# A change to a kernel

A Trainium2 kernel in Tile. Each change is traced through the code before it is run; then its result is given, and at the end why.

## The inputs

From the reference program:

~~~python
D_MODEL = 1024
BATCH = 1
SEQ = 1024
DEPTH = 2
N_MIXERS = 2
CONV_WIDTH = 3
HEAD_DIM = 64
N_Q_HEADS = D_MODEL // HEAD_DIM
N_KV_HEADS = 4
GROUP = N_Q_HEADS // N_KV_HEADS
WINDOW = 128
BLOCK = 128
D_FF = ((8 * D_MODEL // 3 + 255) // 256) * 256
QKV_WIDTH = (N_Q_HEADS + 2 * N_KV_HEADS) * HEAD_DIM
N_CONV_LAYERS = (DEPTH + 1) // 2
N_ATTN_LAYERS = DEPTH // 2
EPS = 1e-6
kernel_name = "hybrid_shortconv_swa_sink_alibi_swiglu"
_drawn_inputs = setup_inputs
def setup_inputs(seed: int = 0) -> dict:
    key = jax.random.key(seed)
    ks = jax.random.split(key, 14)
    f32 = jnp.float32
    d = D_MODEL
    def w(k, shape, fan_in):
        return jax.random.normal(k, shape, f32) * (fan_in ** -0.5)
    return {
        "x": jax.random.normal(ks[0], (BATCH, SEQ, d), f32),
        "conv_w_in": w(ks[1], (N_CONV_LAYERS, d, 3 * d), d),
        "conv_w": w(ks[2], (N_CONV_LAYERS, CONV_WIDTH, d), CONV_WIDTH),
        "conv_w_out": w(ks[3], (N_CONV_LAYERS, d, d), d),
        "attn_w_qkv": w(ks[4], (N_ATTN_LAYERS, d, QKV_WIDTH), d),
        "attn_q_gain": 1.0 + 0.05 * jax.random.normal(ks[5], (N_ATTN_LAYERS, HEAD_DIM), f32),
        "attn_k_gain": 1.0 + 0.05 * jax.random.normal(ks[6], (N_ATTN_LAYERS, HEAD_DIM), f32),
        "attn_sinks": 0.5 * jax.random.normal(ks[7], (N_ATTN_LAYERS, N_Q_HEADS), f32),
        "attn_w_o": w(ks[8], (N_ATTN_LAYERS, N_Q_HEADS * HEAD_DIM, d), N_Q_HEADS * HEAD_DIM),
        "norm_mixer": 1.0 + 0.05 * jax.random.normal(ks[9], (DEPTH, d), f32),
        "norm_ffn": 1.0 + 0.05 * jax.random.normal(ks[10], (DEPTH, d), f32),
        "ffn_w_gate_up": w(ks[11], (DEPTH, d, 2 * D_FF), d),
        "ffn_w_down": w(ks[12], (DEPTH, D_FF, d), D_FF),
    }
def setup_inputs(seed=0):
    import zlib
    import numpy as np
    out = dict(_drawn_inputs(seed))
    spreads = {}
    factors = {'attn_q_gain': 6.288, 'attn_k_gain': 6.275, 'attn_sinks': 200.0}
    for name, (base, spread) in spreads.items():
        noise = np.random.default_rng([zlib.crc32(name.encode()), seed]).standard_normal(out[name].shape)
        drawn = base * np.exp(spread * noise) if base else spread * noise
        out[name] = __import__('jax').numpy.asarray(drawn.astype(out[name].dtype))
    for name, factor in factors.items():
        out[name] = (out[name] * factor).astype(out[name].dtype)
    return out
~~~

## The kernel

This version passes the check below. Parts that the changes do not touch are left out, as marked.

~~~python
import heapq
from collections import deque
from contextlib import ExitStack
from types import SimpleNamespace
import concourse.bass as bass
import concourse.tile as tile
from concourse import mybir
from concourse._compat import with_exitstack
F32 = mybir.dt.float32
F32R = mybir.dt.float32r
AF = mybir.ActivationFunctionType
ALU = mybir.AluOpType
P = 128
D = 1024
T = 1024
NK = D // P
NB = T // P
HD = 64
NH = 16
DFF = 2816
NF = DFF // P
# ... lines 22 to 24 left out
NKV = 4
# ... lines 26 to 40 left out
GROUP = 4
# ... lines 42 to 48 left out
def trunk_kernel(ctx: ExitStack, tc: tile.TileContext, xT, small, table, w_in, w_out, w_kv, w_q, w_o, w_gu, w_dn, out):
    nc = tc.nc
    sb = ctx.enter_context(tc.tile_pool(name="sb", bufs=1))
# ... lines 52 to 55 left out
    def slot(tag, shape=(P, D), dtype=F32, bufs=1):
        uid[0] += 1
        return sb.tile(list(shape), dtype, tag=tag, name=f"{tag}_{uid[0]}", bufs=bufs)
# ... lines 59 to 61 left out
    def open_ends():
# ... lines 63 to 66 left out
        ends["pool"] = ends["stack"].enter_context(
            tc.tile_pool(name=f"pe{uid[0]}", bufs=1, space=bass.MemoryType.PSUM)
# ... lines 69 to 72 left out
    def bank(tag):
# ... lines 74 to 77 left out
        if tag in ("acc0", "acc1"):
            return ends["pool"].tile([P, 512], F32, tag=tag, name=f"{tag}_{uid[0]}", bufs=1)
        return pm.tile([P, 512], F32, tag=tag, name=f"{tag}_{uid[0]}", bufs=1)
    def plain(ap):
        return ap.bitcast(F32)
    class Weights:
        def __init__(self, tags=None):
            self.tags = tags
            self.raw = slot(tags[0]) if tags else slot("WR", bufs=2)
            self.hi = self.lo = None
        def alloc(self):
            if self.tags:
                self.hi, self.lo = (slot(t, dtype=F32R) for t in self.tags[1:])
                return
            self.hi = slot("WH", dtype=F32R, bufs=2)
            self.lo = slot("WL", dtype=F32R, bufs=2)
        def load(self, src, k0, n):
            c = slice(k0 * P, (k0 + n) * P)
            nc.sync.dma_start(self.raw[:, c].rearrange("p (k c) -> p k c", c=P), src)
        def load_pairs(self, src, k0, n):
            c = slice(k0 * P, (k0 + n) * P)
            p = slice(k0 // 2 * P, (k0 + n + 1) // 2 * P)
# ... lines 100 to 103 left out
        def split(self, k0, n, hi_eng, lo_eng):
            c = slice(k0 * P, (k0 + n) * P)
            if self.hi is None:
                self.alloc()
            if hi_eng is act:
                act.copy(self.hi[:, c], self.raw[:, c])
            else:
                hi_eng.tensor_copy(self.hi[:, c], self.raw[:, c])
            lo_eng.tensor_tensor(self.lo[:, c], self.raw[:, c], plain(self.hi)[:, c], ALU.subtract)
    def load_w(src, n, hi_eng=act, lo_eng=dve):
        w = Weights()
        w.load(src, 0, n)
        w.split(0, n, hi_eng, lo_eng)
        return w
    SPARE = ("P0", "P1")
    class Acc:
        def __init__(self, tags=("acc", "acc")):
            self.parts = [(bank(tags[h]), slice(h * 512, h * 512 + 512)) for h in range(len(tags))]
        def half(self, h):
            return self.parts[h][0]
    def product_step(ps, w, xs, k, first, last):
        wh = w.hi[:, k * P : (k + 1) * P]
        wl = w.lo[:, k * P : (k + 1) * P]
        for j in (0, 1):
            for h in (0, 1):
                c = slice(h * 512, h * 512 + 512)
                pe.matmul(ps.half(h), wh, xs[:, j, c], start=first and j == 0, stop=False)
            yield
        for h in (0, 1):
            c = slice(h * 512, h * 512 + 512)
# ... lines 134 to 139 left out
    def product_by_halves(ps, w, operands, n, chunk):
        i = 0
        for k0 in range(0, n, chunk):
            for h in (0, 1):
                c = slice(h * 512, h * 512 + 512)
                if k0 == 0:
                    ps.parts.append((bank("acc"), c))
                for k in range(k0, k0 + chunk):
                    kc = slice(k * P, (k + 1) * P)
                    for j, (wp, xp) in enumerate(((w.hi, 0), (w.hi, 1), (w.lo, 0))):
# ... lines 150 to 169 left out
    for tag in ("WR", "WH", "WL"):
        slot(tag, bufs=2)
# ... lines 172 to 181 left out
    def finish_x(stage, m, first, hi_eng=act, ss_eng=pool, parts=1):
# ... lines 183 to 187 left out
        cs = [slice(i * D // parts, (i + 1) * D // parts) for i in range(parts)]
        for c in cs:
            if hi_eng is act:
# ... lines 191 to 193 left out
        for c in cs:
            dve.scalar_tensor_tensor(xs[:, 1, c], X[m][:, c], g, plain(xs[:, 0, c]), ALU.mult, ALU.subtract)
# ... lines 196 to 198 left out
        else:
            sq = slot(("G2", "G11")[m % 2])
            act.activation(sq, X[m], AF.Square)
            ss_eng.tensor_tensor(state["ss"], state["ss"], sq, ALU.add)
    def rsqrt(y, m, shape):
        t = slot("rs_t", shape, bufs=2)
# ... lines 205 to 208 left out
        dve.tensor_scalar(t, t, -0.5, 1.5, ALU.mult, ALU.add)
        dve.tensor_tensor(y, y, t, ALU.mult)
    def token_r():
        r = slot("r", (P, NB))
        m = slot("rs_m", (P, NB))
        for h in range(2):
            c = slice(h * 4, h * 4 + 4)
# ... lines 216 to 219 left out
    def token_mean(h, m):
# ... lines 221 to 224 left out
        dve.tensor_scalar(m, ps[:, 0:4], 1.0 / D, EPS, ALU.mult, ALU.add)
    def token_r_rows():
        ss = state["ss"]
        one = slot("s0", (P, P), F32R)
        dve.memset(plain(one), 1.0)
        hi, lo = slot("G3", dtype=F32R), slot("G4", dtype=F32R)
        m, t, rb = slot("G2"), slot("G5"), slot("G0")
        for h in range(2):
            c = slice(h * 512, h * 512 + 512)
            act.copy(hi[:, c], ss[:, c])
            dve.tensor_tensor(lo[:, c], ss[:, c], plain(hi)[:, c], ALU.subtract)
            ps = bank(("P2", "P3")[h])
            pe.matmul(ps, one, hi[:, c], start=True, stop=False)
            pe.matmul(ps, one, lo[:, c], start=False, stop=True)
            dve.tensor_scalar(m[:, c], ps, 1.0 / D, EPS, ALU.mult, ALU.add)
# ... lines 240 to 243 left out
            dve.scalar_tensor_tensor(rb[:, c], t[:, c], 1.5, rb[:, c], ALU.add, ALU.mult)
        return rb
    def add_x(m, ps):
        for src, c in ps.parts:
            dve.tensor_tensor(X[m][:, c], src, X[m][:, c], ALU.add)
# ... lines 249 to 256 left out
    def conv_layer():
# ... lines 258 to 263 left out
        def load_parts(k, n):
            load_b(k, n)
            wx.load_pairs(w_in[2 * NK], k, n)
            wc.load_pairs(w_in[NK], k, n)
        def load_x(k, c=slice(0, D)):
# ... lines 269 to 271 left out
        dve.memset(plain(zero), 0.0)
# ... lines 273 to 275 left out
        load_x(0, slice(0, 512))
        load_b(0, 1)
        load_x(0, slice(512, D))
# ... lines 279 to 281 left out
        load_parts(1, 1)
        for k in range(NK):
            if 0 < k < NK - 1:
                load_x(k + 1)
                if k % 2:
                    load_parts(k + 1, 2)
            if k == 4:
                nc.sync.dma_start(cst[:, C_SINK:], small[:, C_SINK:])
            if k < 2 or k % 2 == 0:
                n = 1 if k < 2 else 2
                for w in (wb, wx, wc):
                    w.split(k, n, act, dve)
# ... lines 294 to 300 left out
        for k in range(0, NK, 2):
            wc1.split(k, 2, act, dve)
        line = Line()
        at = line.at
        line.end = -2 * 18 * MM
# ... lines 306 to 310 left out
        def mean():
# ... lines 312 to 316 left out
            dve.tensor_scalar(r["m"], ps[:, 0:NB], 1.0 / D, EPS, ALU.mult, ALU.add)
# ... lines 318 to 348 left out
        in_sums = [tc.dram_tile((4, P, 4 * P), F32, name=f"s0_{u}") for u in range(GROUP)]
        for u in range(GROUP):
            it = {}
            at(-30.0 + u, load_pair, it, f"A{2 + u}", *sources(u))
            at((-9.0, -5.5, 3.5, 6.0)[u], sums_in_place, it, 0, 4)
            at((-6.4, -2.9, 6.1, 8.6)[u], store_sums, it, in_sums[u])
        kept = {name: tc.dram_tile((P, T), F32, name=f"in_{name}") for name in ("b0", "x0", "c0", "c1")}
# ... lines 356 to 369 left out
        def t_sum(out_, a, b):
            dve.tensor_tensor(out_(), a(), b(), ALU.subtract)
        def part(p, odd, h):
            return lambda: X[2 * p + odd][:, halves[h]]
        def t2(p):
            def get():
                if p // 2 not in T2:
                    T2[p // 2] = slot("WL", (P, 2, HALF), bufs=2)
# ... lines 378 to 412 left out
        def taps(j, h, u_of, t):
# ... lines 414 to 419 left out
            def add(s):
                a = max(c.start, s)
                y = Y[j][:, a : c.stop]
                dve.scalar_tensor_tensor(y, u_of()[:, a - s : c.stop - s], w[2 - s], y, ALU.mult, ALU.add)
            at(t, first)
            at(t + 0.8, add, 1)
            at(t + 0.85, add, 2)
# ... lines 427 to 429 left out
        def unit_product(u, k, tag, direct):
# ... lines 431 to 450 left out
            def add(x):
                dve.tensor_tensor(x(), get(), x(), ALU.add)
            s3 = lambda: units[u, "s3"]
            flat = lambda: units[u, "sa"]
            def c22():
                dve.tensor_tensor(s3(), units[u, "b"], s3(), ALU.add)
            if k == 0:
                def f():
                    units[u, "sa"] = slot(sa_tags[u])
                    act.copy(sa(0), get())
                at(t + 0.05, f)
            if k == 1:
                at(t + 0.05, add, lambda: sa(0))
                if kind == "cc" and direct:
                    at(t + 0.8, gate, j, 0, lambda: sa(0))
            if k == 2:
                if direct:
                    at(t + 0.05, lambda: act.copy(sa(1), get()))
                else:
                    at(t + 0.05, add, lambda: sa(1))
            if k == 3 and direct:
                def f():
                    units[u, "s3"] = slot(f"s{u % 2}", (P, HALF))
                    act.copy(s3(), get())
# ... lines 475 to 478 left out
            if k == 3 and not direct:
                at(t + 0.05, add, s3)
                if kind == "bx":
                    at(t + 0.8, lambda: dve.tensor_tensor(sa(1), s3(), sa(1), ALU.mult))
            if k == 5 and not direct:
                def f():
                    if u in (2, 3):
                        units[u, "s3"] = X[2 * u - 2 - 2 * (u == 2)][:, lo_half]
                    else:
                        units[u, "s3"] = slot(f"s{u % 2}", (P, HALF))
                    act.copy(s3(), get())
                at(t + 0.05, f)
                at(t + 0.1, add, lambda: sa(1))
            if k == 6 and not direct:
                at(t + 0.05, lambda: act.copy(sa(1), get()))
            if k == 6 and direct:
                at(t + 0.05, add, lambda: sa(1))
# ... lines 496 to 518 left out
        def unit_weights(u, t):
            it = {}
            srcs = sources(u)
            def load1():
                units[u, "w1"] = slot("WR", (P, 2, 4 * P), bufs=2)
                nc.sync.dma_start(units[u, "w1"], srcs[0])
            def load2():
                units[u, "w2"] = slot("WH", (P, 2, 4 * P), bufs=2)
                nc.sync.dma_start(units[u, "w2"], srcs[1])
            def first():
                a, b = (slot("WL", (P, 2, 4 * P), bufs=2) for _ in range(2))
# ... lines 530 to 556 left out
        def back(name, tag, t):
            def load():
                R[name] = slot(tag)
                nc.sync.dma_start(R[name], kept[name])
            def mult(h):
                dve.tensor_tensor(R[name][:, halves[h]], R[name][:, halves[h]], rows[h], ALU.mult)
            at(t, load)
# ... lines 564 to 569 left out
        back("x0", "X0", t + 41.0)
# ... lines 571 to 578 left out
        def split_z(j, tag, h, t):
            it = {}
            def hi():
                if z[j] is None:
                    z[j] = pair_slot(tag)
                it["steps"] = split_steps(z[j][:, 0, halves[h]], z[j][:, 1, halves[h]], Y[j][:, halves[h]])
                it["steps"][0]()
            at(t, hi)
            at(t + 0.7, lambda: it["steps"][1]())
        def load_again(m, t):
            def load():
                X[m] = slot(f"X{m}")
                load_x(m)
            at(t, load)
# ... lines 593 to 618 left out
            line=line,
            lead_in=lead_in,
            slots=(
                ("XS0", "XS1"),
                ("XS2", "XS3"),
                ("XS4", "XS5"),
                ("A0", "A1"),
                ("XS6", "XS7"),
                ("A2", "A3"),
                ("A4", "A5"),
            ),
        )
        return line, mixer
    xres = [tc.dram_tile((P, T), F32, name=f"xres{m}") for m in range(NK)]
# ... lines 633 to 638 stand in the diff
        def __init__(self):
            self.end = 0.0
            self.parts = []
            self.heap = []
            self.n = 0
        def at(self, t, f, *args):
            self.n += 1
            heapq.heappush(self.heap, (t, self.n, f, args))
        def work(self, n, f, *args):
            self.parts.append((self.end, f, args))
            self.end += n * MM
        def until(self, t):
            while self.heap and self.heap[0][0] <= t + 1e-6:
                _, _, f, args = heapq.heappop(self.heap)
# ... lines 653 to 658 left out
    def sums_of(a11, a12, a21, a22, s2, s3, s1, s4):
        return [
            lambda: dve.tensor_tensor(s3, a11, a21, ALU.subtract),
            lambda: dve.tensor_tensor(s2, a22, s3, ALU.subtract),
            lambda: dve.tensor_tensor(s4, a12, s2, ALU.subtract),
            lambda: dve.tensor_tensor(s1, a21, a22, ALU.add),
        ]
    def weight_sums(dst, w1, w2, j0, n, raw_tag, sum_tag, line=None, t=0.0):
        c = slice(j0 * P, (j0 + n) * P)
        it = {}
        def load():
            raw = slot(raw_tag, (P, 2, 2, 2 * P), bufs=2 if raw_tag == "WL" else 1)[:, :, :, 0 : n * P]
            nc.sync.dma_start(raw[:, 0], w1[:, :, c])
            nc.sync.dma_start(raw[:, 1], w2[:, :, c])
            it["raw"] = raw
        def add():
            raw = it["raw"]
            s = it["s"] = slot(sum_tag, (P, 4, 2 * P), bufs=2 if sum_tag == "WL" else 1)[:, :, 0 : n * P]
            for f in sums_of(raw[:, 0, 0], raw[:, 0, 1], raw[:, 1, 0], raw[:, 1, 1], s[:, 3], s[:, 0], s[:, 2], s[:, 1]):
                f()
        def store():
            nc.gpsimd.dma_start(dst[:, :, c].rearrange("s p c -> p s c"), it["s"])
        if line is None:
            load()
            add()
            store()
        else:
            line.at(t, load)
            line.at(t + 7.0, add)
            line.at(t + 9.5, store)
    def load_pair(it, tag, w1, w2):
        it["raw"] = slot(tag, (P, 2, 2, 4 * P))
        for i, w in enumerate((w1, w2)):
            nc.sync.dma_start(it["raw"][:, i], w)
    def sums_in_place(it, i=0, n=2):
        raw = it["raw"]
        a11, a12, a21, a22 = raw[:, 0, 0], raw[:, 0, 1], raw[:, 1, 0], raw[:, 1, 1]
        for o, a, b, op in (
            (a11, a11, a21, ALU.subtract),
            (a21, a21, a22, ALU.add),
            (a22, a22, a11, ALU.subtract),
            (a12, a12, a22, ALU.subtract),
        )[i : i + n]:
            dve.tensor_tensor(o, a, b, op)
    def store_sums(it, dst):
        nc.gpsimd.dma_start(dst.rearrange("s p c -> p s c"), it["raw"].rearrange("p w e c -> p (w e) c"))
    def split_steps(out_hi, out_lo, raw, lo_eng=dve):
        return (
            lambda: act.copy(out_hi, raw),
            lambda: lo_eng.tensor_tensor(out_lo, raw, plain(out_hi), ALU.subtract),
        )
    def scheme(line, ring_tags):
        at = line.at
        units = {}
        def rooms(tags):
            out_ = []
            for tag in tags:
                if tag in ("WH", "WL"):
                    out_.append(lambda tag=tag: (slot(tag, (P, 2, 4 * P), F32R, bufs=2), tag))
# ... lines 718 to 730 left out
        def load_raw(it, src, n):
            raw = slot(("WR", "WH")[raws["n"] % 2], (P, 4 * P), bufs=2)[:, 0 : n * P]
# ... lines 733 to 735 left out
        def split_granule(it, raw_of, n, room, t, lo_eng=dve):
            def hi():
                w, it["tag"] = room()
                it["w"] = w
                raw = raw_of()
                it["steps"] = split_steps(w[:, 0, 0 : n * P], w[:, 1, 0 : n * P], raw, lo_eng)
                it["steps"][0]()
            at(t, hi)
            at(t + 0.8, lambda: it["steps"][1]())
        def granule_work(it, n, ops_of, j, bank_of, start, stop, cut=1):
            for e in range(n):
                last = stop and e == n - 1
                def three(e=e, last=last):
# ... lines 749 to 751 left out
                    c = slice(e * P, (e + 1) * P)
                    parts = cut if last else 1
                    for i in range(parts):
                        q = slice(i * HALF // parts, (i + 1) * HALF // parts)
# ... lines 756 to 759 left out
        def ring_granule(n, ops_of, j, bank_of, start, stop, src=None, raw_of=None, room=None, split=True, lo_eng=dve, cut=1):
            it = {}
            t = line.end
            if src is not None:
                at(t - LEAD - 7.0, load_raw, it, src, n)
                raw_of = lambda: it["raw"]
            if split:
                split_granule(it, raw_of, n, room or ring_room, t - LEAD, lo_eng)
            granule_work(it, n, ops_of, j, bank_of, start, stop, cut)
            if split and room is None:
# ... lines 770 to 777 left out
        return SimpleNamespace(
# ... lines 779 to 788 left out
    def operands_of(line, slots):
        B = {k: [] for k in range(KINDS)}
        def put(k, p, src, t, lo_eng=dve):
            it = {}
            def hi():
                if not B[k]:
                    B[k] = [slot(tag, (P, 2, 2, HALF), F32R) for tag in slots[k]]
                o = B[k][p // 2][:, p % 2]
                it["steps"] = split_steps(o[:, 0, :], o[:, 1, :], src(), lo_eng)
                it["steps"][0]()
            line.at(t, hi)
            line.at(t + 0.9, lambda: it["steps"][1]())
        return B, put
    def channel_mixer(layer, next_stage, src_of, operands, raw_tags, extra_tags, slots, line, lead_in):
        at = line.at
        n_op = NK
        tail = n_op * 3 * MM
        unit = 12 * MM
        tools = scheme(line, [f"G{(3 + i) % RING}" for i in range(RING)])
        units, rooms, ring, ring_room = tools.units, tools.rooms, tools.ring, tools.ring_room
        load_raw, split_granule, granule_work = tools.load_raw, tools.split_granule, tools.granule_work
# ... lines 810 to 835 stand in the diff
            c = slice(h * HALF, h * HALF + HALF)
            if (h, m) not in tails:
                tag = ("P0", "P2", "P1")[m % 3] if layer and h == 0 else "acc"
                tails[h, m] = tail_weights(h, m, line.end), bank_at(("tail", h, m), "x", tag)
            w, get = tails[h, m]
            for k in ks:
                def three(k=k):
                    hi, lo = w()
                    xs = operands[k]
                    ps = get()
                    kc = slice(k * P, (k + 1) * P)
                    pe.matmul(ps, hi[:, kc], xs[:, 0, c], start=k == 0, stop=False, skip_group_check=True)
                    pe.matmul(ps, hi[:, kc], xs[:, 1, c], start=False, stop=False, skip_group_check=True)
                    pe.matmul(ps, lo[:, kc], xs[:, 0, c], start=False, stop=k == n_op - 1, skip_group_check=True)
                line.work(3, three)
        def tail_item(h, m, k0=0):
            c = slice(h * HALF, h * HALF + HALF)
            tail_part(h, m, range(k0, n_op))
            get = tails[h, m][1]
            t = line.end
            def square():
                if layer and h == 0 and m == 0:
                    units["sq"] = slot("A2", (P, 3, HALF))
                if m == 0:
                    state["ss", h] = units["sq"][:, 2] if layer and h == 0 else slot(f"s{h}", (P, HALF))
                    act.activation(state["ss", h], X[m][:, c], AF.Square)
                else:
                    if layer and h == 0:
# ... lines 864 to 867 left out
            at(t + 0.05, lambda: dve.tensor_tensor(X[m][:, c], get(), X[m][:, c], ALU.add))
            at(t + 0.8, square)
            at(t + 0.9, lambda: nc.gpsimd.dma_start(xres[m][:, c], X[m][:, c]))
            if m:
                at(t + 1.6, lambda: dve.tensor_tensor(state["ss", h], state["ss", h], units["sq", h, m], ALU.add))
        B, put = operands_of(line, slots)
        def half_chain(h, t):
# ... lines 875 to 880 left out
            def guess():
                v["m"] = slot("hr_m", (P, NB, 2), bufs=2)[:, 0:4, 0]
                v["r"] = slot("hr_t", (P, NB, 2), bufs=2)[:, 0:4, 0]
                dve.tensor_scalar(v["m"], v["ps"][:, 0:4], 1.0 / D, EPS, ALU.mult, ALU.add)
# ... lines 885 to 893 left out
        def scale(h, m):
            c = slice(h * HALF, h * HALF + HALF)
            g0 = C_GAIN + (1 if layer == 0 else 3) * NK
# ... lines 897 to 900 left out
        for m in range(NK):
            n = first_items.get((0, m), 0)
            begin1 += (n_op - n) * 3 * MM if n < n_op else 0.0
        origin = begin1 - 8 * tail
        begin2 = begin1 + 8 * tail
        for h in (0, 1):
            for m in range(NK):
                if first_items.get((h, m), 0) < n_op:
                    tail_item(h, m, first_items.get((h, m), 0))
        whole = len(raw_tags) == GROUP
        early = {(k, u): {} for k in range(3 if whole else 2) for u in range(GROUP)}
# ... lines 912 to 917 left out
        def load_first(u):
# ... lines 919 to 921 left out
            nc.sync.dma_start(pairs[u]["raw"][:, 0], w_gu[layer, u])
        for u in range(GROUP):
            if whole:
                t = (origin + 4.0, origin + 12.0, begin1 + 1.0, begin1 + 8.0)[u]
                at(t, load_pair, pairs[u], raw_tags[u], w_gu[layer, u], w_gu[layer, NF + u])
                ts = (t + 8.0, t + 10.0, t + 18.0)
                at(t + 12.0, sums_in_place, pairs[u], 0)
                at(t + (15.2 if u == 3 else 14.0), sums_in_place, pairs[u], 2)
                at(t + (16.7 if u == 3 else 15.5), store_sums, pairs[u], first_sums[layer][u])
# ... lines 931 to 933 left out
            for k in range(len(ts)):
                split_granule(early[k, u], lambda u=u, k=k: first_raw(u, k), 4, extra_rooms[u] if k == 2 else ring_room, ts[k])
# ... lines 936 to 950 left out
        def sum_t1(p):
            b11, b12, b21, b22 = t_lo(p)
            dve.tensor_tensor(b11, b12, b11, ALU.subtract)
        def sum_t2(p):
            if p % 2 == 0:
                T2[p // 2] = slot("WL", (P, 2, HALF), bufs=2)
            b11, b12, b21, b22 = t_lo(p)
            dve.tensor_tensor(T2[p // 2][:, p % 2], b22, b11, ALU.subtract)
        def sum_t3(p):
            b11, b12, b21, b22 = t_lo(p)
            dve.tensor_tensor(b12, b22, b12, ALU.subtract)
        def sum_t4(p):
            b11, b12, b21, b22 = t_lo(p)
            dve.tensor_tensor(b21, b21, T2[p // 2][:, p % 2], ALU.subtract)
# ... lines 965 to 989 left out
        def unit_product(u, k, tag, direct):
# ... lines 991 to 994 left out
            if u < GROUP:
                srcs = {0: w_gu[layer, u][:, 0], 1: w_gu[layer, u][:, 1], 4: w_gu[layer, NF + u][:, 1]}
                if (k, u) in early:
                    it = early[k, u]
# ... lines 999 to 1001 left out
                else:
                    src = srcs[k] if k in srcs else first_sums[layer][u][SUMS[k]]
# ... lines 1004 to 1016 left out
                def f():
                    units[u, "sa"] = slot(f"G{8 + u % 4}", (P, 2, HALF))
                    act.copy(sa(0), get())
                at(t + 0.05, f)
            if k == 1:
                at(t + 0.05, lambda: dve.tensor_tensor(sa(0), get(), sa(0), ALU.add))
# ... lines 1023 to 1025 left out
            def c22():
                dve.tensor_tensor(units[u, "s3"], units[u, "b"], units[u, "s3"], ALU.add)
            if k == 3:
                def f():
                    tag = f"s{u % 2}" if u not in (2, 3) else "X0" if u == 2 else "X2"
                    units[u, "s3"] = slot(tag, (P, HALF))
                    act.copy(units[u, "s3"], get())
# ... lines 1033 to 1037 left out
            if k == 4:
                def f():
                    H[u] = slot(("X4", "X6", "X1", "X3")[u % 4])
                    dve.tensor_tensor(H[u][:, lo_half], get(), sa(0), ALU.mult)
                def g():
                    nc.gpsimd.dma_start(hidden[layer][u // 4][u % 2, u // 2 % 2], H[u][:, lo_half])
                at(t + 0.05, f)
                at(t + 0.8, g)
            if k == 6:
                at(t + 0.05, lambda: dve.tensor_tensor(sa(1), get(), sa(1), ALU.add))
                at(t + 0.8, lambda: silu(sa(1)))
                at(t + 1.6, lambda: dve.tensor_tensor(H[u][:, hi_half], units[u, "s3"], sa(1), ALU.mult))
                if u % 2:
                    dst = hidden[layer][u // 4]
                    q = u // 2 % 2
                    tt = {}
                    def f():
                        tt["a"], tt["b"] = slot("X5", (P, 2, HALF)), slot("X7", (P, 2, HALF))
                        he = H[u - 1]
                        dve.tensor_tensor(tt["b"][:, 1], he[:, hi_half], he[:, lo_half], ALU.subtract)
                        dve.tensor_tensor(tt["a"][:, 0], H[u][:, hi_half], tt["b"][:, 1], ALU.subtract)
                    def g():
                        dve.tensor_tensor(tt["a"][:, 1], H[u][:, hi_half], H[u - 1][:, hi_half], ALU.subtract)
                        dve.tensor_tensor(tt["b"][:, 0], H[u][:, lo_half], tt["a"][:, 0], ALU.subtract)
# ... lines 1062 to 1075 left out
        def unit_weights(u, t):
            it = {}
            def load1():
                units[u, "w1"] = slot("WR", (P, 2, 4 * P), bufs=2)
                nc.sync.dma_start(units[u, "w1"], w_gu[layer, u])
            def load2():
                units[u, "w2"] = slot("WH", (P, 2, 4 * P), bufs=2)
                nc.sync.dma_start(units[u, "w2"], w_gu[layer, NF + u])
            def first():
                a, b = (slot("WL", (P, 2, 4 * P), bufs=2) for _ in range(2))
# ... lines 1086 to 1100 left out
        def next_operand(m, h, t):
            c = slice(h * HALF, h * HALF + HALF)
            def hi():
                g = cst[:, C_GAIN + next_stage * NK + m : C_GAIN + next_stage * NK + m + 1]
                if m not in xs:
                    xs[m] = pair_slot(f"XS{m}")
                act.activation(xs[m][:, 0, c], X[m][:, c], AF.Copy, scale=g)
            def lo():
                g = cst[:, C_GAIN + next_stage * NK + m : C_GAIN + next_stage * NK + m + 1]
                dve.scalar_tensor_tensor(xs[m][:, 1, c], X[m][:, c], g, plain(xs[m][:, 0, c]), ALU.mult, ALU.subtract)
            at(t, hi)
            at(t + 0.9, lo)
        def down_product(u, k, granules):
            m1, m2 = 2 * u, 2 * u + 1
            srcs = {0: w_dn[layer, m1][:, 0], 1: w_dn[layer, m1][:, 1], 4: w_dn[layer, m2][:, 1]}
            src = srcs[k] if k in srcs else down_sums[layer][u][SUMS[k]]
            name = {1: "d1", 5: "e", 6: "e"}.get(k, "d")
            get = bank_at(u, name, bank_tag(u, k))
            for g in granules:
                n = min(4, PAIRS - 4 * g)
                c = slice(4 * g * P, (4 * g + n) * P)
                last = 4 * g + n == PAIRS
                cut = 2 if next_stage is None and k == KINDS - 1 and u == GROUP - 1 else 1
# ... lines 1124 to 1128 left out
            c = slice(h * HALF, h * HALF + HALF)
            if cut > 1:
                for i, queue in enumerate((nc.sync, nc.scalar)):
                    q = slice(i * HALF // 2, (i + 1) * HALF // 2)
                    f = slice(c.start + q.start, c.start + q.stop)
                    at(t + 0.05, lambda q=q, f=f: dve.tensor_tensor(X[m][:, f], get()[:, q], X[m][:, f], ALU.add))
                    at(t + 0.05, lambda f=f, queue=queue: queue.dma_start(out[m * P : (m + 1) * P, f], X[m][:, f]))
                return
            at(t + 0.05, lambda: dve.tensor_tensor(X[m][:, c], get(), X[m][:, c], ALU.add))
            if k in (0, 2, 3):
                return
            if next_stage is not None:
                at(t + 0.9, lambda: nc.sync.dma_start(xmid[m][:, c], X[m][:, c]))
            if next_stage is None:
# ... lines 1143 to 1145 left out
            def square():
                sq = slot(f"s{h}", (P, HALF)) if first else slot("WL", (P, HALF), bufs=2)
# ... lines 1148 to 1153 left out
            if not first:
                at(t + 1.6, lambda: dve.tensor_tensor(state["ss", h], state["ss", h], units["sq", k, u], ALU.add))
# ... lines 1156 to 1158 left out
        steady_begins = line.end
        steady(GROUP, 0)
        steady(GROUP, 1)
        begin = line.end + 7 * (NF - GROUP) * unit - 2 * unit
        for u in range(GROUP, NF):
            more = u + 1 < NF
            unit_weights(u, line.end)
            for k in (2, 5, 3):
                steady(u, k)
            if more:
                steady(u + 1, 0)
            else:
                down_product(0, 0, [0])
            steady(u, 4)
            if more:
                steady(u, 6)
                steady(u + 1, 1)
            else:
                down_product(1, 0, [0])
                steady(u, 6)
        pieces = [(m, j, min(2, PAIRS - j)) for j in range(0, PAIRS, 2) for m in range(GROUP)]
        step = (begin - 14.0 - steady_begins - 12.0) / len(pieces)
        for i, (m, j, n) in enumerate(pieces):
            weight_sums(
                down_sums[layer][m], w_dn[layer, 2 * m], w_dn[layer, 2 * m + 1], j, n, "X0", "X2", line, steady_begins + 12.0 + step * i
            )
        order = ((0, 1, 2), (5, 3, 4), (6, 0, 1), (2, 4, 5), (3, 6, 0), (1, 2, 4), (5, 3, 6))
        slots2 = [[tag for k in ks for tag in slots[k]] for ks in order]
        down = 3 * PAIRS * MM
        staging = deque(["G10", "G11"])
        at(begin - 5 * unit, staging.append, "G8")
        at(begin + 8.5, staging.append, "G9")
        def load_hidden(k, i, t, t_split):
            n = min(2, PAIRS - 2 * i)
            it = {}
            def load():
                it["tag"] = staging.popleft()
                it["raw"] = slot(it["tag"], (P, 2, HALF))[:, 0:n]
                nc.sync.dma_start(it["raw"], hidden[layer][i][k, 0:n].rearrange("j p c -> p j c"))
            def hi():
                o = HB[k][i] = slot(slots2[k][i], (P, 2, 2, HALF), F32R)
                it["steps"] = split_steps(o[:, 0:n, 0, :], o[:, 0:n, 1, :], it["raw"])
                it["steps"][0]()
            def lo():
                it["steps"][1]()
                staging.append(it["tag"])
            at(t, load)
            at(t_split, hi)
            at(t_split + 1.2, lo)
        for i, d in enumerate((7.6, 7.0, 4.7, 4.2, 3.2, 1.6)):
            load_hidden(0, i, begin - d * unit, begin - (d - 2.2) * unit)
        for k in range(1, KINDS):
            s = begin + GROUP * down * k
            for i in range(SLOTS):
                load_hidden(k, i, s - 26.5 + 4.0 * i, s - 20.0 + 4.0 * i)
        def load_x(m):
            X[m] = slot(f"X{m}")
            nc.sync.dma_start(X[m], xres[m])
        for m, d in ((0, 1.0), (2, 1.5), (1, 2.0), (3, 2.5), (4, 17.0), (6, 20.0), (5, 22.0), (7, 22.5)):
            at(begin + d, load_x, m)
        for g in range(3):
            for u in range(0 if g else 2, GROUP):
                down_product(u, 0, [g])
        assert abs(line.end - begin - GROUP * down) < 1e-3
        for k in range(1, KINDS):
            if k == KINDS - 1 and next_stage is not None:
                t = line.end
                for i, (m, h) in enumerate([(m, 0) for m in range(NK)] + [(m, 1) for m in range(1, NK, 2)]):
# ... lines 1227 to 1233 stand in the diff
                    first_sums[1][u], w_gu[1, u], w_gu[1, NF + u], 2 * (i % 2), 2, "WL", "WL", line, begin + 20.0 + 12.0 * i
                )
        return SimpleNamespace(xs=xs, ring=ring, begin=begin)
    def attention_layer(line, mixer):
        at = line.at
        xs = mixer.xs
        end0 = line.end
        pt_tag, pv_tag = "acc2", "acc3"
        small_mm = 0.42
        small_turn = 0.42
        def prepare():
            act.preload_act_table_set("natural_log_exp_and_others")
            sinks = cst[:, C_SINK : C_SINK + NH]
            dve.tensor_scalar(sinks, sinks, -1.0, None, ALU.mult)
# ... lines 1248 to 1253 left out
        def token_r(h):
            c = slice(h * 4, h * 4 + 4)
# ... lines 1256 to 1263 left out
        raw = {}
# ... lines 1265 to 1267 left out
        def split_kv(k):
            src = raw["kv", k // 2][:, k % 2]
            if k < 6:
                room = slot(("WR", "WH", "WL")[k // 2], (P, 2, 2 * NKV * HD), F32R, bufs=2)
            else:
                if k == 6:
                    raw["a2"] = slot("A2", (P, 2, 2, 2 * NKV * HD), F32R)
                room = raw["a2"][:, k - 6]
            WKV[k] = room
            return split_steps(room[:, 0], room[:, 1], src)
# ... lines 1278 to 1280 left out
        def split_q(k):
            if k < 4:
                room = slot(("A3", "A0", "A1", "A4")[k], (P, 2, D), F32R)
                WQ[k] = room[:, 0], room[:, 1]
            else:
                WQ[k] = tuple(slot(f"X{2 * (k - 4) + i}", dtype=F32R) for i in (0, 1))
            return split_steps(WQ[k][0], WQ[k][1], raw["q", k])
        def split_at(t, f, k, d):
            it = {}
            def hi():
                it["s"] = f(k)
                it["s"][0]()
            at(t, hi)
# ... lines 1294 to 1296 left out
        for k, t in enumerate((-13.6, -12.4, -11.2, -10.0, 1.3, 2.7, -4.0, -3.2)):
            split_at(end0 + t, split_kv, k, 0.8)
        for k, t in enumerate((-14.5, -14.4, -11.9, -9.2, -7.2, -4.5, -1.8, 0.2)):
            at(end0 + t, load_q, k)
        for k, t in enumerate((-2.0, -0.9, 0.2, 1.9, 3.9, 5.2, 6.6, 8.2)):
            split_at(end0 + t, split_q, k, 1.2)
        room = {}
        def load_table():
            room["T"] = slot("A5", (P, NH, P))
            nc.sync.dma_start(room["T"], table.rearrange("p (h c) -> p h c", c=P))
        at(end0 + 0.3, load_table)
        kv_ps, q_ps = {}, {}
        def piece(ps_of, b, k, w):
            def three():
                ps = ps_of()
                x = xs[k]
                t = slice(b * P, (b + 1) * P)
                hi, lo = w()
                pe.matmul(ps, x[:, 0, t], hi, start=k == 0, stop=False)
                pe.matmul(ps, x[:, 0, t], lo, start=False, stop=False)
                pe.matmul(ps, x[:, 1, t], hi, start=False, stop=k == NK - 1)
# ... lines 1318 to 1328 left out
        def q_piece(m, k):
            c = slice((m % 2) * HALF, (m % 2 + 1) * HALF)
            piece(get_bank(q_ps, m, q_tag(m)), m // 2, k, lambda: (WQ[k][0][:, c], WQ[k][1][:, c]))
        def mean_rows(d, b, n):
            d["m"] = slot("at_m", (P, 8), bufs=2)[:, 0:n]
            pool.tensor_scalar(d["m"], d["ss"], 1.0 / HD, tok["eps"][:, b : b + 1], ALU.mult, ALU.add)
        def guess_rows(d, b, n):
            d["y"] = slot("at_y", (P, 8), bufs=2)[:, 0:n]
            act.activation(d["y"], d["ss"], AF.Ln, scale=1.0 / HD, bias=tok["eps"][:, b : b + 1])
            act.activation(d["y"], d["y"], AF.Exp, scale=-0.5)
        def newton_rows(d, n):
            t = slot("at_t", (P, 8), bufs=2)[:, 0:n]
            pool.tensor_tensor(t, d["y"], d["y"], ALU.mult)
            pool.tensor_tensor(t, t, d["m"], ALU.mult)
            pool.tensor_scalar(t, t, -0.5, 1.5, ALU.mult, ALU.add)
            pool.tensor_tensor(d["y"], d["y"], t, ALU.mult)
        KV = {}
        def side_room(i):
            if "side" not in room:
                room["side"] = slot("G11", (P, 2, QUAD * P))
            return room["side"][:, i]
# ... lines 1350 to 1353 left out
        def dv_room(b):
            if ("dv", b % 2) not in room:
                room["dv", b % 2] = slot(("G10", "G3")[b % 2], (P, 2, NKV, 2, HD), F32R)
            return room["dv", b % 2]
        def v_room(b):
            if "v" not in room:
                room["v"] = [slot(f"G{8 + i}", (P, 2, NKV, 2, HD), F32R) for i in (0, 1)]
            return room["v"][b % 4 // 2][:, b % 2]
# ... lines 1362 to 1369 left out
        def kv_v_lo(b):
            v = v_room(b + 1)
            dve.scalar_tensor_tensor(
                v[:, :, 1, :], kv_heads(b, 1), tok["r"][:, b : b + 1], plain(v[:, :, 0, :]), ALU.mult, ALU.subtract
            )
        def kv_sum(b):
            KV[b]["ss"] = slot("at_s", (P, 8), bufs=2)[:, 0:NKV]
            dve.tensor_reduce(KV[b]["ss"], KV[b]["sq"], mybir.AxisListType.X, ALU.add)
# ... lines 1378 to 1386 left out
        def key_rooms(c):
            if "kz" not in room:
                room["kz"] = [slot(f"G{6 + i}", (P, 2, 2, 2, P), F32R) for i in (0, 1)]
            return room["kz"][c]
# ... lines 1391 to 1394 left out
        def key_hi(b, c, g):
            rows = slice(g * HD, (g + 1) * HD)
            act.activation(key_rooms(c)[rows, g, 0, b % 2, :], KT[b, c][rows, 0:P], AF.Copy, scale=state["qkg"][rows])
        def key_lo(b, c, g):
            rows = slice(g * HD, (g + 1) * HD)
            kz = key_rooms(c)
            dve.scalar_tensor_tensor(
# ... lines 1402 to 1404 left out
                plain(kz)[rows, g, 0, b % 2, :],
                ALU.mult,
                ALU.subtract,
            )
        def key_twice(b, c, g):
            rows, rest = slice(g * HD, (g + 1) * HD), slice((1 - g) * HD, (2 - g) * HD)
            kz = key_rooms(c)
            nc.sync.dma_start(plain(kz)[rest, g, :, b % 2, :], plain(kz)[rows, g, :, b % 2, :])
        def dv_sum(b, i):
            d, v, w = scratch(), plain(v_room(b + 1)), plain(v_room(b))
            if i == 0:
                pool.tensor_tensor(d, v[:, :, 0, :], w[:, :, 0, :], ALU.subtract)
            elif i == 1:
                pool.tensor_tensor(d, d, v[:, :, 1, :], ALU.add)
            else:
                pool.tensor_tensor(d, d, w[:, :, 1, :], ALU.subtract)
        def v_down(b, n=HD):
            nc.sync.dma_start(plain(v_room(b))[0:n], plain(v_room(b + 1))[0:n])
# ... lines 1423 to 1426 left out
        def dv_lo(b):
            d = dv_room(b)
            dve.scalar_tensor_tensor(
                d[0:HD, 0, :, 1, :], scratch()[0:HD], -1.0, plain(d)[0:HD, 0, :, 0, :], ALU.mult, ALU.subtract
            )
            pool.tensor_tensor(d[HD:P, 1, :, 1, :], scratch()[HD:P], plain(d)[HD:P, 1, :, 0, :], ALU.subtract)
        def dv_twice(b):
            d = plain(dv_room(b))
# ... lines 1435 to 1442 left out
        def q_sum(m):
            QC[m]["ss"] = slot("at_s", (P, 8), bufs=2)
            dve.tensor_reduce(QC[m]["ss"], QC[m]["x"], mybir.AxisListType.X, ALU.add)
# ... lines 1446 to 1459 left out
        def q_hi(m, e):
            if e == 0:
                Q[m] = slot(f"G{4 + m % 2}", (P, 2, QUAD * P), F32R)
            rows = slice(e * HD, (e + 1) * HD)
            act.copy(Q[m][rows, e], QC[m]["ps"][rows])
        def q_lo(m, e):
            rows, rest = slice(e * HD, (e + 1) * HD), slice((1 - e) * HD, (2 - e) * HD)
            dve.tensor_tensor(Q[m][rest, e], QC[m]["ps"][rows], plain(Q[m])[rows, e], ALU.subtract)
# ... lines 1468 to 1472 left out
        def e_room(u):
            if "E" not in room:
                room["E"] = slot("G2", (P, D + 16))[:, 0 : 2 * QUAD * (P + 1)].rearrange(
                    "p (i h c) -> p i h c", i=2, h=QUAD
                )
            return room["E"][:, u % 2]
        def scores(u):
# ... lines 1480 to 1483 left out
            twin = ends["pool"].tile([P, 2, 512], F32, tag="twin", name=f"twin_{u}", bufs=1)
# ... lines 1485 to 1501 left out
        def bias(u):
# ... lines 1503 to 1505 left out
            dve.tensor_tensor(e_room(u)[:, :, 0:P], o if b == 0 else p, room["T"][:, h : h + QUAD, :], ALU.add)
# ... lines 1507 to 1513 left out
        def least(u):
            S[u]["mx"] = slot("at_x", (P, QUAD), bufs=2)
            dve.tensor_reduce(S[u]["mx"], e_room(u), mybir.AxisListType.X, ALU.min)
        def exponents(u):
            den = S[u]["den"] = slot("at_d", (P, QUAD), bufs=2)
# ... lines 1519 to 1533 left out
        def turn_rooms():
            if "PT" not in room:
                room["PT"] = slot("G0", (P, 2, QUAD * P), F32R), slot("G1", (P, 2, 2, QUAD, HD), F32R)
            return room["PT"]
# ... lines 1538 to 1541 left out
        def turn_lo(u):
            t = turn_rooms()[0]
            dve.tensor_tensor(t[:, 1], S[u]["pt"], plain(t[:, 0]), ALU.subtract)
# ... lines 1545 to 1549 left out
        def under(u):
            o = plain(turn_rooms()[1])
# ... lines 1552 to 1571 left out
        def o_room(n):
            if n % 2 == 0:
                if "o" not in room:
                    room["o"] = slot("s1", (P, QUAD * P))
                return room["o"]
# ... lines 1577 to 1582 left out
        def o_add(u):
            o = o_rows(u)
            dve.tensor_tensor(o, S[u]["pv"][HD:P, :], o, ALU.add)
# ... lines 1586 to 1592 left out
        def o_lo(n, part=range(QUAD)):
            for i in part:
                pool.tensor_tensor(o_at(n, i, 1), o_room(n)[:, i * P : (i + 1) * P], plain(o_at(n, i, 0)), ALU.subtract)
        def lead_in(tail_part, tail_item):
# ... lines 1597 to 1625 left out
            def turn_keys(b, c, t_hi, t_lo):
                line.work(small_turn, key_turn, b, c)
                t_hi = line.end + 0.05 if t_hi is None else t_hi
                t_lo = line.end + 0.5 if t_lo is None else t_lo
# ... lines 1630 to 1780 left out
        channel_mixer(
            1,
            None,
            lambda m: w_o[m],
# ... lines 1785 to 1848 left out
        "w_o": _tiles(inp["attn_w_o"][0][o_rows]),
        "w_gu": np.stack([_pair_tiles(w) for w in inp["ffn_w_gate_up"]]),
        "w_dn": np.stack([_pair_tiles(w) for w in inp["ffn_w_down"]]),
# ... lines 1852 to 1868 left out
~~~

## The check

Each version is built for the chip and then run in the instruction-level simulator with its race detector on. The run must end, and the outputs must be finite and agree with the reference within bounds. A version can fail by a data race, a semaphore race, a deadlock, NaN or inf, wrong values, a read of memory that it has not written, or a refusal by the build. The simulator fills memory that was never written with NaN and refuses most reads of bytes that still belong to an earlier tile. Tile gives a tile its slot at its first write; tiles of one tag take their slots in the order in which the code first writes them, while other ready work may be reordered; a deadlock over slots is found when the kernel is built.

## Change 1, to the kernel above

~~~diff
--- before.py
+++ after.py
@@ -633,6 +633,7 @@
     xmid = [tc.dram_tile((P, T), F32, name=f"xmid{m}") for m in range(NK)]
     first_sums = [[tc.dram_tile((4, P, 4 * P), F32, name=f"s1_{l}_{u}") for u in range(GROUP)] for l in range(2)]
     down_sums = [[tc.dram_tile((4, P, PAIRS * P), F32, name=f"s2_{l}_{u}") for u in range(GROUP)] for l in range(2)]
+    wo_parts = [tc.dram_tile((2, P, NK * P), F32, name=f"wo{m}") for m in range(NK)]
     hidden = [[tc.dram_tile((KINDS, 2, P, HALF), F32, name=f"h_{l}_{i}") for i in range(SLOTS)] for l in range(2)]
     lo_half, hi_half = slice(0, HALF), slice(HALF, T)
     class Line:
@@ -810,26 +811,25 @@
         ring_granule, bank_at = tools.ring_granule, tools.bank_at
         def tail_weights(h, m, t):
             it = {}
-            c = slice(0, n_op * P)
-            early = layer == 1 and h == 0 and 0 < m < 5
             def load():
                 it["w"] = Weights()
                 it["w"].load(src_of(m), 0, n_op)
             def hi():
+                c = slice(0, n_op * P)
                 it["w"].alloc()
                 it["steps"] = split_steps(it["w"].hi[:, c], it["w"].lo[:, c], it["w"].raw[:, c])
                 it["steps"][0]()
-            def lo(i):
-                h = slice(i * n_op * P // 4, (i + 1) * n_op * P // 4)
-                w = it["w"]
-                pool.tensor_tensor(w.lo[:, h], w.raw[:, h], plain(w.hi)[:, h], ALU.subtract)
-            at(t - (17.0 if early else 14.0), load)
-            at(t - (8.2 if early else 5.2), hi)
-            if early:
-                for i in range(4):
-                    at(t - (5.0 if m < 4 else 4.0) + 1.3 * i, lo, i)
+            def load_parts():
+                tag = ("WR", "WH", "WL")[(NK * h + m) % 3]
+                it["w"] = SimpleNamespace(hi=slot(tag, dtype=F32R, bufs=2), lo=slot(tag, dtype=F32R, bufs=2))
+                for e, room in enumerate((it["w"].hi, it["w"].lo)):
+                    nc.sync.dma_start(plain(room), wo_parts[m][e])
+            if layer == 1:
+                at(t - 13.0, load_parts)
             else:
-                at(t - (2.6 if layer == 1 and h == 0 and m == 5 else 4.2), lambda: it["steps"][1]())
+                at(t - 14.0, load)
+                at(t - 5.2, hi)
+                at(t - 4.2, lambda: it["steps"][1]())
             return lambda: (it["w"].hi, it["w"].lo)
         tails = {}
         def tail_part(h, m, ks):
@@ -1227,7 +1227,25 @@
                     next_operand(m, h, t + 0.5 + 2.0 * i)
             for u in range(GROUP):
                 down_product(u, k, [0, 1, 2])
+        def split_ahead(m, j, t):
+            c = slice(4 * j * P, 4 * (j + 1) * P)
+            it = {}
+            def load():
+                it["raw"] = slot("WL", (P, 4 * P), bufs=2)
+                nc.sync.dma_start(it["raw"].rearrange("p (k c) -> p k c", c=P), w_o[m][:, 4 * j : 4 * j + 4])
+            def hi():
+                it["w"] = slot("WL", (P, 2, 4 * P), F32R, bufs=2)
+                it["steps"] = split_steps(it["w"][:, 0], it["w"][:, 1], it["raw"], pool)
+                it["steps"][0]()
+            def store():
+                nc.gpsimd.dma_start(wo_parts[m][:, :, c].rearrange("e p c -> p e c"), plain(it["w"]))
+            at(t, load)
+            at(t + 5.0, hi)
+            at(t + 5.8, lambda: it["steps"][1]())
+            at(t + 7.3, store)
         if layer == 0:
+            for i in range(2 * NK):
+                split_ahead(i // 2, i % 2, begin + 111.0 + 6.0 * i)
             for i in range(2 * GROUP):
                 u = i // 2
                 weight_sums(
~~~

### Trace

1. Hunks in order.
 - Hunk 1: `wo_parts`, eight DRAM tiles (2, P, 1024) F32.
 - Hunk 2: `tail_weights`. Layer 1 drops raw load, `hi` and `lo`, and instead loads two F32R tiles of one tag among WR, WH, WL (bufs=2) at t-13. Layer 0 keeps -14, -5.2 and -4.2.
 - Hunk 3: `split_ahead`, 16 calls in layer 0 at `begin + 111.0 + 6.0 * i`. Each takes a raw tile (P, 512) and a pair tile (P, 2, 512), both tag WL, and stores into `wo_parts`. The calls are registered before the existing `weight_sums` loop.

2. Do the bytes in `wo_parts` cover what is read? For m, j=0 stores columns 0:512 and j=1 stores 512:1024, for e=0 (hi) and e=1 (lo). `wo_parts[m][:, :, c].rearrange("e p c -> p e c")` is [P, 2, 512], the shape of `plain(it["w"])`. `load_parts` reads `wo_parts[m][e]`, [P, 1024], into a [P, 1024] room. Each of the 16 halves is written once, and the layer 1 tails are traced after layer 0's down phase. Shapes and coverage close.

3. Are the new operands legal? `act.copy` and `pool.tensor_tensor` touch only SBUF. The subtraction takes raw, the plain view of hi, and writes F32R lo, the same form the removed pool `lo` used. The DMAs are F32 to F32 through `plain`, so no cast arises on the sync queue. The GpSimd store is likewise F32.

4. Is hi/lo in one tag workable in `load_parts`? Let i = 8h+m, with tag i%3. Items 0, 3, 6 take both WR slots. With `tail = n_op * 3 * MM`, item i-3's last matmul ends two tails before item i, and the loads of items i-1 and i-2 are in other tags and earlier in the order. Item i's DMA waits for item i-3's matmuls, and those need nothing that item i loads. No cycle appears among the tails. The lead-in lines that interleave them are left out.

5. Now the WL order inside the down phase of layer 0. Existing users include `weight_sums(... "WL", "WL", line, begin + 20.0 + 12.0 * i)`. Its raw tile is first written at t, its sum tile at `t + 7.0`, and the store is at `t + 9.5`. For i=0 that is begin+20, +27 and +29.5. For i=6: +92, +99, +101.5. For i=7: +104, +111, +113.5. Two slots suffice, since the raw tile dies at the add and the sum dies at the store.

6. `split_ahead` alone, i=0: raw at +111, pair at +116, lo at +116.8, store at +118.3. For i=1: raw at +117, pair at +122. For i=8: raw at +159, pair at +164. The sequence raw0, pair0, raw1, pair1 works. raw1 takes raw0's slot after lo0, and pair1 takes pair0's after its store. The `square` tiles of WL between them are short-lived: their reader at t+1.6 needs no later WL tile.

7. The seam: does `split_ahead` i=0 interleave with `weight_sums` i=7? Both have an event at begin+111: the load of raw0, and `add`, which first writes the sum tile. The heap orders by `(t, self.n, f, args)`. The additions are `begin + 111.0 + 0` against `(begin + 20.0 + 84.0) + 7.0`. All addends are whole numbers, so within one binade both results are the same float and the tie goes to the smaller n. The `split_ahead` loop stands ahead of the `weight_sums` loop under `if layer == 0:`, so its load has the smaller n and runs first.

8. The resulting WL order is ws7.raw (+104), split0.raw (+111), ws7.s (+111), split0.w (+116).
 - ws7.raw holds slot A until the four subtractions and additions of `add` have read it, and those write ws7.s.
 - split0.raw takes slot B, free once ws6.s was stored. It holds B until `it["steps"][1]()` has run, and that step writes split0.w.
 - ws7.s needs A or B. A is released only by the instructions that write ws7.s. B is released only after split0.w is written, and split0.w comes after ws7.s in the tag's order.
 
 Nothing releases either slot. Any square tile nearby also needs one of the two and frees neither. This is a closed cycle. It would be avoided only if rounding across a power of two put the `add` time one ulp lower; `begin`'s value rests on unprinted lines.

9. The other end of the window, independent of rounding. The last call is i=15: raw at begin+201, pair at +206, store at +208.3. The down phase ends at `begin + GROUP * down * 7`, with `down = 3 * PAIRS * MM`. With PAIRS = 11 (22 row blocks) that is 924 MM. `MM` is unprinted; the Trainium skill's TensorE page gives about 215.7 ns for a warm 512-column matmul, which puts `end0` near begin+199.3. `split_kv(4)` and `split_kv(5)` take WL at end0+1.3 and end0+2.7, about +200.6 and +202.

10. The order there, `square` tiles left out, is i14.w (+200), kv4 (+200.6), i15.raw (+201), kv5 (+202), i15.w (+206). kv4 takes i14.raw's slot and i15.raw takes i14.w's after the store. kv5 then needs a slot. i15.raw is held until i15.w is written, which stands after kv5. kv4 lives until the last block's k=4 matmuls, and each block's accumulation also needs `WKV[5]`. Is it saved by a somewhat larger MM? While i15.w (+206) comes after kv4 (end0+1.3), kv4 and i15.raw still occupy both slots. It is free only if end0 exceeds begin+204.7, an MM above about 0.2215. This second cycle is therefore likely but depends on the hidden constant.

11. Is the store-to-load dependence through DRAM ordered? Both sides use the tracked tile `wo_parts[m]`, so the sync load waits for the GpSimd store's completion. No race opens there.

12. Weighing: data, shapes and operands hold. The fault met first is the WL slot cycle at begin+111 (step 8), which follows from the tie order in the heap. A second one at the attention boundary (step 10) is probable. Both would be found when the kernel is built, before any value is computed. The forecast is a deadlock over the WL slots.

Verdict before the run: it deadlocks (chance of passing: 10 in 100).

### Result

The version deadlocked.

~~~text
DeadlockException: Deadlock detected!
Tile WL_1059_7097 (needed by I-7098, InstTensorTensor from kernel.py::662) is waiting for a slot of tag 'WL' of pool 'sb' (bufs=2); all of that tag's slots are held by WL_1048_7038, WL_1058_7095.
Tile WR_1065_7131 (needed by I-7132, InstDMACopy from kernel.py::735) is waiting for a slot of tag 'WR' of pool 'sb' (bufs=2); all of that tag's slots are held by WR_1050_7048, WR_1057_7086.
If the tiles on a line above must be live at the same time, raise bufs= for their tag or give some of them another tag.
  line 1883, in kernel: with tile.TileContext(nc) as tc:
~~~

## Trying a fix

Step 8: `WL_1059_7097` is ws7.s, wanted at line 662; holders `WL_1048_7038` and `WL_1058_7095` are ws7.raw and split0.raw. The `WR` line is likely fallout. Retimed, the new raw tiles start after 111 and end before step 10's `split_kv`.

~~~diff
--- before.py
+++ after.py
@@ -1241,10 +1241,10 @@
                 nc.gpsimd.dma_start(wo_parts[m][:, :, c].rearrange("e p c -> p e c"), plain(it["w"]))
             at(t, load)
-            at(t + 5.0, hi)
-            at(t + 5.8, lambda: it["steps"][1]())
-            at(t + 7.3, store)
+            at(t + 4.0, hi)
+            at(t + 4.8, lambda: it["steps"][1]())
+            at(t + 6.3, store)
         if layer == 0:
             for i in range(2 * NK):
-                split_ahead(i // 2, i % 2, begin + 111.0 + 6.0 * i)
+                split_ahead(i // 2, i % 2, begin + 112.0 + 4.5 * i)
             for i in range(2 * GROUP):
                 u = i // 2
~~~

The first raw tile now follows ws7.s by 1.0, and each pair precedes the next raw tile by 0.5, so the WL order stays raw, pair. The last pair comes at begin+183.5, before kv4 near +200.6 by step 9's estimate. No space is added. The main risk is a second, hidden fault: a layer 1 tail now needs both slots of WR, WH or WL, and left-out rooms in WH or WL may hold one. Chance of passing: 62 in 100.

The patched version passed the check.

The pass bears out that the retiming removes the cycle; the patched version was not run on a chip. It cures the fault and keeps `wo_parts`, the splits and the layer 1 loads. It gives up time between load and split, 5.0 down to 4.0. Start, step and offsets were changed together, so none is proven alone. That the `WR` line is fallout was a guess at left-out lines. Registering the 16 calls after the `weight_sums` loop would also turn the tie; that version was not run, and it would leave the late calls of step 10 where they are.

## Why change 1 failed

The stated check gives the rule: a tile takes its slot at its first write, in written order within a tag. With `bufs=2`, a tile that is freed only by the write of a later tile needs the second slot to come free by itself. Before the change the `weight_sums` tiles had that: no long-held WL tile came between a raw tile and its sum tile.

On a chip. The build stops while the instructions are being ordered, so no program exists and nothing reaches a chip.

The trace in hindsight. The forecast was right, and by the true cause. Steps 7 and 8 decided it, and they hold.

The result settles step 8's doubt about rounding, since ids 7095 and 7097 show the split tile directly before the sum tile. Steps 9 and 10 rest on the unprinted `MM` and `PAIRS`; their second cycle was never met. The patched version takes its last pair tile at begin+183.5, ahead of the estimated kv4, so its pass does not tell whether that cycle was real.

To carry over. When a change adds two-tile users to a two-slot tag, merge their first writes with those of every existing user by time, ties by push order. Check that any tile, new or old, whose first write falls between that of a raw tile and that of the tile whose writing frees it is itself released without waiting for a later tile of the tag.
